# A change to a kernel

A Trainium2 kernel in raw Bass. Each change is traced through the code before it is run; then its result is given, and at the end why.

## The inputs

From the reference program:

~~~python
D_MODEL = 2048
BATCH = 1
SEQ = 256
DEPTH = 1
N_MEM = 256
BRANCH_W = 1024
N_BRANCH = 3
CHUNK = 128
SG_GROUPS = 8
SG_GROUP_W = BRANCH_W // SG_GROUPS
SSM_GROUP_W = 16
SSM_GROUPS = BRANCH_W // SSM_GROUP_W
SSM_STATE = 64
XA_HEADS = 4
XA_HEAD_DIM = BRANCH_W // XA_HEADS
N_IN = 7 * BRANCH_W + N_BRANCH * D_MODEL
EPS = 1e-6
DT_MIN = 1e-3
DT_MAX = 1e-1
EIG_CLIP = 1e-4
N_MIXERS = 2
GRID_W = 64
N_HEADS = 16
HEAD_DIM = D_MODEL // N_HEADS
WIN_H_MAX = 8
WIN_W = 16
CONV_WIDTH = 31
D_FF = 4 * D_MODEL
N_CONV_LAYERS = (DEPTH + N_MIXERS - 1) // N_MIXERS
N_NA_LAYERS = DEPTH // N_MIXERS
NORM_EPS = 1e-5
_drawn_inputs = setup_inputs
def setup_inputs(seed=0):
    out = dict(first_inputs(seed))
    for name, value in second_inputs(seed + 1).items():
        if name != "x":
            out[name + "_2"] = value
    return out
def setup_inputs(seed=0):
    import zlib
    import numpy as np
    out = dict(_drawn_inputs(seed))
    spreads = {}
    factors = {'mem_norm_g': 8.0,
     'sg_ln_g': 18.998,
     'sg_ln_b': 64.0,
     'ssm_a_re': 64.0,
     'ssm_a_im': 27.88,
     'ssm_log_dt': 28.112,
     'ssm_b_re': 38.296,
     'ssm_b_im': 38.296,
     'ssm_c_re': 37.992,
     'ssm_c_im': 38.536,
     'glu_w': 16.614,
     'glu_b': 64.0,
     'norm_mix_g_2': 6.061,
     'norm_ffn_g_2': 3.997,
     'final_norm_g_2': 7.809,
     'conv_b_pw1_2': 6.134,
     'conv_b_dw_2': 10.161,
     'conv_ln_g_2': 5.571,
     'conv_ln_b_2': 6.591,
     'conv_b_pw2_2': 4.078,
     'sg_b': 3.342}
    for name, (base, spread) in spreads.items():
        noise = np.random.default_rng([zlib.crc32(name.encode()), seed]).standard_normal(out[name].shape)
        drawn = base * np.exp(spread * noise) if base else spread * noise
        out[name] = __import__('jax').numpy.asarray(drawn.astype(out[name].dtype))
    for name, factor in factors.items():
        out[name] = (out[name] * factor).astype(out[name].dtype)
    return out
~~~

## The kernel

This version passes the check below. Parts that the changes do not touch are left out, as marked.

~~~python
import math
from contextlib import ExitStack
import numpy as np
import concourse.bass as bass
from concourse import mybir
F32 = mybir.dt.float32
F32R = mybir.dt.float32r
I32 = mybir.dt.int32
ALU = mybir.AluOpType
ACT = mybir.ActivationFunctionType
AX = mybir.AxisListType.X
T = 256
RAW, WN = 7, 4
CH = 1024
MAGIC = 12582912.0
C_OFF = {}
_n = 0
for _name, _w in (("pre", 16), ("memg", 16), ("post", 16), ("glub", 8), ("d", 8), ("mix", 16), ("ffn", 16),
                  ("fin", 16), ("bpw1", 32), ("bdw", 16), ("lng", 16), ("lnb", 16), ("bpw2", 16),
                  ("glng", 8), ("glnb", 8), ("wdw", 496), ("are", 32), ("aim", 32), ("ldt", 32), ("iota", 16)):
    C_OFF[_name] = (_n, _w)
    _n += _w
NCONST = _n
class Job:
    def __init__(self, stage, t, kind, name, idx, nch):
        self.stage, self.t, self.kind, self.name, self.idx, self.nch = stage, t, kind, name, idx, nch
        self.banks, self.before, self.members = [], [], ()
        self.end = self.half = self.comb = self.evac = self.col = self.grp = 0
        self.tells = False
# ... lines 30 to 86 left out
    def one(stage, t, kind, name, idx, nch):
        group(Job(stage, t, kind, name, idx, nch))
# ... lines 89 to 141 left out
ON_PE = (4, 7, 10, 13, 14, 15)
ON_DVE = [t for t in range(16) if t not in ON_PE]
STEP, JOBS = plan()
NC = len(STEP)
ENDED = {}
# ... lines 147 to 149 left out
AT = {(j.stage, j.t): j for j in JOBS}
def end(stage, t):
    return AT[stage, t].end
def first(stage, t=0):
    return next(c for c in range(NC) if STEP[c][0] is AT[stage, t])
P1, P1_END = first("p1g"), end("cv", 15)
def ended(c, stage):
    return next((j for j in ENDED.get(c, ()) if j.stage == stage), None)
PLAIN = {c for c in range(NC) if STEP[c][0].kind == "C"}
ON_POOL = {c for c in range(4, 32, 2)} | (set(range(P1, P1_END + 12)) - set(range(P1_END, P1_END + 3)) -
                                             PLAIN)
LOW_V, LOW_G, HIGH = {}, {}, {}
# ... lines 162 to 165 left out
RX = 5
MEM_SQ, MEM_R = 17, 23
MEM_N = 26
S5_SET, S5_SIN, S5_STEP = 50, 67, 5
BIAS = 36
S5 = 81
Q_ORDER = (3, 0, 1, 2)
LN_V, Z = 48, 55
ATT = 112
GELU, GELU_STEP = 168, 11
class Waits:
    def __init__(self, e):
        self.e, self.seen, self.n = e, {}, 0
    def wait_ge(self, sem, v):
        if self.seen.get(id(sem), 0) < v:
            self.e.wait_ge(sem, v)
            self.seen[id(sem)] = v
    def own(self):
        self.n += 1
        return 1
class HiLo:
    def __init__(self, both, n):
        self.hi, self.lo = both[:, 0:n, :], both[:, n:2 * n, :]
        self.both = both.rearrange("p (h n) t -> p h n t", h=2)
# ... lines 190 to 225 left out
TAPS = taps_plan()
PIVOT, NEXT = end("gt", 8) + 2, end("gt", 12) + 2
OUT, FFN = first("out"), first("up")
CENTRED = ((0, 4), (4, 4), (8, 4), (12, 1), (13, 2), (15, 1))
NORMED = ((0, 1), (1, 1)) + tuple((t, 2) for t in range(2, 16, 2))
NORMED_FOR = [next(n + 1 for n, (t, nt) in enumerate(NORMED) if t <= k < t + nt) for k in range(16)]
POST = end("out", 15)
HIGH_POST = range(POST + 3, POST + 11)
LN2 = P1_END
LAST_PAD = end("gt", 15)
HIGH_LN = range(LN2 + 4, LN2 + 10)
def hybrid(nc, a, out):
    with ExitStack() as ctx:
        _build(nc, a, out, ctx)
def _build(nc, a, out, ctx):
    def sem(name):
        return ctx.enter_context(nc.semaphore(name))
    ctx.enter_context(nc.sbuf_tensor("arena", [128, 212800 // 4], F32))
    base = 16512
    def at(name, off, n, dt=F32):
        return nc.alloc_sbuf_tensor_at(name, [128, n], dt, offset=base + off)[:, :]
    K1 = 1024
# ... lines 248 to 250 left out
    o_YX = o_YA + 16 * K1
    o_YB = o_YX + 16 * K1
    o_X = o_YB + 16 * K1
    o_M = o_X + 16 * K1
    o_F = o_M + 16 * K1
# ... lines 256 to 259 left out
    def tiles(name, off, n, dt=F32):
        return at(name, off, n * T, dt).rearrange("p (n t) -> p n t", t=T)
    def pair2(name, off):
        return at(name, off, 512).rearrange("p (r t) -> p r t", r=2)
    Hr = tiles("Hr", o_H, 32, F32R)
# ... lines 265 to 277 left out
    uT = tiles("uT", o_F + 8 * K1, 8)
    Bs = at("Bs", o_F + 16 * K1, 2048).rearrange("p (r t n) -> p r t n", r=2, t=8)
    Cs = at("Cs", o_F + 24 * K1, 2048).rearrange("p (r k n) -> p r k n", r=2, k=32)
    tab = at("tab", o_F + 32 * K1, 2048).rearrange("p (s w k n) -> p s w k n", s=2, w=2, k=32)
    sq0 = tiles("sq0", o_YB, 16)
    ang = at("ang", o_YB, 1024)
    angt = at("angt", o_YB + 4 * K1, 1024)
    ct = at("ct", o_YB + 8 * K1, 2048).rearrange("p (r k n) -> p r k n", r=2, k=32)
    sv = at("sv", o + 4 * K1, 512).rearrange("p (i n) -> p i n", n=32)
    wcs = [pair2(f"wcs{i}", o_YB + 2 * i * K1) for i in range(2)]
    wsc = pair2("wsc", o_YB + 4 * K1)
    wpt = pair2("wpt", o_YB + 6 * K1)
    wm1 = pair2("wm1", o_YB + 8 * K1)
    wm2 = pair2("wm2", o_YB + 10 * K1)
    wn = [pair2(f"wn{i}", o_YB + (12 + 2 * i) * K1) for i in range(2)]
    wn_early = [pair2(f"wnE{i}", o_YX + (12 + 2 * i) * K1) for i in range(2)]
    wn_late = [pair2(f"wnL{i}", o_X + (12 + 2 * i) * K1) for i in range(2)]
    sgw = at("sgw", o_F, 1024).rearrange("p (g t) -> p g t", g=8)
    sgb = at("sgb", o_F + 4 * K1, 1024).rearrange("p (g t) -> p g t", g=8)
    qT = tiles("qT", o_X, 8)
    KT = tiles("KT", o_X + 8 * K1, 8)
    vn = at("vn", o_M, 2048).rearrange("p (c n) -> p c n", c=2)
    zb = tiles("zb", o_M + 8 * K1, 8)
    pT = at("pT", o_YX, 512).rearrange("p (m t) -> p m t", m=2)
    F0 = tiles("F0", o_F, 16)
    upad = [at(f"upad{i}", o_F + 28 * K1 + i * 1152, 286) for i in range(4)]
    F1 = tiles("F1", o_YB, 16)
    fold = [tiles(f"fold{i}", o_F + (8 + 4 * i) * K1, 4) for i in range(2)]
    wide = [at(f"wide{i}", o_F + i * 1152, 288) for i in range(6)]
# ... lines 307 to 312 left out
    bank = [ctx.enter_context(nc.psum_tensor(f"bank{i}", [128, 512], F32))[:, :] for i in range(8)]
# ... lines 314 to 327 left out
    hb = small[:, 16:32]
    r_mem, r_x = Pb
    st = small[:, 32:64]
    mA = keep[0]
    def cv(name, i=0):
        off = C_OFF[name][0] + i
        return cst[:, off:off + 1]
    def cvs(name):
        off, width = C_OFF[name]
        return cst[:, off:off + width]
    rr = cvs("ldt")
    def states(tt, q):
        return wn[q] if q < 2 else (wn_early if tt < 4 else wn_late)[q - 2]
    S5_BANK = (3, 4, 5, 6)
    def row(ap):
        return ap.rearrange("p (o t) -> p o t", o=1)
    s_raw = [sem(f"s_raw{i}") for i in range(RAW)]
    s_cst0, s_cst, s_bc, s_sg, s_out = sem("s_cst0"), sem("s_cst"), sem("s_bc"), sem("s_sg"), sem("s_out")
    s_x = [sem(f"s_x{i}") for i in range(4)]
    s_mem = [sem(f"s_mem{i}") for i in range(4)]
    s_xa = [sem(f"s_xagain{i}") for i in range(4)]
    s_v, s_a, s_p = sem("s_v"), sem("s_a"), sem("s_p")
    s_hi, s_low_v, s_low_g, s_mm = sem("s_hi"), sem("s_low_v"), sem("s_low_g"), sem("s_mm")
    s_half, s_comb, s_evac = sem("s_half"), sem("s_comb"), sem("s_evac")
    s_sum, s_mean, s_eps, s_root, s_rstd = sem("s_sum"), sem("s_mean"), sem("s_eps"), sem("s_root"), sem("s_rstd")
    s_ones, s_id = sem("s_ones"), sem("s_id")
    s_x0h, s_x0l, s_xq = sem("s_x0h"), sem("s_x0l"), sem("s_xq")
    s_xn, s_hh, s_hl = sem("s_xn"), sem("s_hh"), sem("s_hl")
    s_mq, s_mn, s_mh, s_ml = sem("s_mq"), sem("s_mn"), sem("s_mh"), sem("s_ml")
    s_u = sem("s_u")
    s_ang, s_sin, s_s5 = sem("s_ang"), sem("s_sin"), sem("s_s5")
    s_tab, s_bu, s_m, s_n, s_n4, s_cy, s_s5y = (sem("s_tab"), sem("s_bu"), sem("s_m"), sem("s_n"), sem("s_n4"),
                                               sem("s_cy"), sem("s_s5y"))
    s_gq, s_gpoly, s_gth, s_gy, s_gph, s_gpl = (sem("s_gq"), sem("s_gpoly"), sem("s_gth"), sem("s_gy"),
                                                sem("s_gph"), sem("s_gpl"))
    s_glb, s_glt, s_glu = sem("s_glb"), sem("s_glt"), sem("s_glu")
    s_tril, s_wsum, s_bias = sem("s_tril"), sem("s_wsum"), sem("s_bias")
    s_vmean, s_vc, s_vsq, s_veps, s_vroot, s_vrstd, s_vn = (sem("s_vmean"), sem("s_vc"), sem("s_vsq"), sem("s_veps"),
                                                            sem("s_vroot"), sem("s_vrstd"), sem("s_vn"))
    s_zmm, s_z, s_zu = sem("s_zmm"), sem("s_z"), sem("s_zu")
    s_sil, s_gm, s_gh, s_gl = sem("s_sil"), sem("s_gm"), sem("s_gh"), sem("s_gl")
    s_gate, s_mg, s_mgh, s_mgl = sem("s_gate"), sem("s_mg"), sem("s_mgh"), sem("s_mgl")
    s_sc, s_max, s_exp, s_soft, s_tr, s_pt, s_pv, s_o = (sem("s_sc"), sem("s_max"), sem("s_exp"), sem("s_soft"),
                                                         sem("s_tr"), sem("s_pt"), sem("s_pv"), sem("s_o"))
    s_psq, s_f0, s_fsq, s_xsq = sem("s_psq"), sem("s_f0"), sem("s_fsq"), sem("s_xsq")
# ... lines 373 to 385 left out
    def kept(j):
        return None if j.kind == "C" else {"au": scr[2 * j.t % 4], "ag": scr[(2 * j.t + 1) % 4], "g0": scr[j.t % 4], "xg": scr[j.t % 4],
                "g2": scr[j.t % 2], "b2": scr[2 + j.t % 2], "g1": Xf[:, j.t % 16, :], "glu": scr[j.t % 4],
                "bg": scr[j.t % 4], "b1": scr[j.t % 4], "bx": uT[:, j.t % 8, :], "q": qT[:, j.t % 8, :],
                "k": KT[:, j.t % 8, :], "b0": Mf[:, j.t % 16, :], "out": scrB[j.t % 2], "a": scrB[2 * j.t % 8],
                "gt": scrB[(2 * j.t + 1) % 8], "up": scrB[j.t % 8]}[j.stage]
    def done(w, j):
        if j.grp:
            w.wait_ge(s_grp, j.grp)
        else:
            w.wait_ge(s_mm, j.end)
    def of(j):
        return bank[j.banks[0]][:, j.col:j.col + T]
    def slot(t):
        return bank[4 + t % 2][:, 0:T]
    def conv_done(w, ts):
        w.wait_ge(s_conv, sum(t <= max(ts) for t in ON_DVE))
        for t in ON_PE:
            if t in ts:
                w.wait_ge(s_evac, AT["cv", t].evac)
    def sync(e):
        w = Waits(e)
        def chunk(c):
            j, i = STEP[c]
            e.dma_start(raw[:, c % RAW, :], a[j.name][j.idx, i, :, :]).then_inc(s_raw[c % RAW], 16)
        def shift(t):
            i = ON_PE.index(t)
            w.wait_ge(s_pad, t + 1)
            e.dma_start(a["padded"][i, :, :], wide[i]).then_inc(s_away, 16)
            w.wait_ge(s_away, 16 * (i + 1))
            for r in range(4):
                e.dma_start(shifted[i][32 * r:32 * r + 32, :, :], a["padded"][i, :, :].rearrange(
                    "(g c) x -> c g x", g=4)[:, :, r:r + 284]).then_inc(s_shift[i % 3], 16)
# ... lines 419 to 429 left out
        for c in range(1, NC + 1):
# ... lines 431 to 443 left out
            if c in (10, 14):
                e.dma_start(Cs[:, c // 4 - 2, :, :], a["CT"][:, c // 4 - 2, :, :]).then_inc(s_bc, 16)
            if c == 16:
                e.dma_start(sgw[:, :, :], a["sgw"]).then_inc(s_sg, 16)
# ... lines 448 to 457 left out
    def gpsimd(e):
        w = Waits(e)
        def low(c):
            if c not in ON_POOL:
                return
            w.wait_ge(s_hi, HIGH[c])
            if c >= P1 + 3:
                w.wait_ge(s_rstd, 4)
            if c >= P1_END + 3:
                w.wait_ge(s_wide, 3)
            e.tensor_tensor(wl[:, c % RAW, :], raw[:, c % RAW, :], wh[:, c % WN, :].bitcast(F32),
                            ALU.subtract).then_inc(s_low_g, 1)
        def tables(n):
            k = n // 4 * 4 + Q_ORDER[n % 4]
            cs = wcs[n % 2]
            d, p = (x.rearrange("p r (a b) -> p r a b", a=16) for x in (cs, wpt))
            def sides(r, j):
                return (tab[:, 0, r, k, :][:, :, None].broadcast_to((128, 16, 16)),
                        tab[:, 1, j, k, :][:, None, :].broadcast_to((128, 16, 16)))
            w.wait_ge(s_s5, 1)
            if n >= 2:
                w.wait_ge(s_n, n - 1)
            e.tensor_tensor(d[:, 0, :, :], *sides(0, 0), ALU.mult)
            e.tensor_tensor(d[:, 1, :, :], *sides(1, 0), ALU.mult).then_inc(s_p, w.own())
            if n >= 1:
                w.wait_ge(s_tab, n)
            e.tensor_tensor(p[:, 0, :, :], *sides(0, 1), ALU.mult)
            e.tensor_tensor(p[:, 1, :, :], *sides(1, 1), ALU.mult).then_inc(s_p, w.own())
            w.wait_ge(s_p, w.n)
            e.tensor_tensor(cs[:, 0, :], cs[:, 0, :], wpt[:, 1, :], ALU.subtract)
            e.tensor_tensor(cs[:, 1, :], cs[:, 1, :], wpt[:, 0, :], ALU.add).then_inc(s_tab, 1)
        e.memset(ident, 0.0).then_inc(s_p, w.own())
        w.wait_ge(s_p, w.n)
        e.affine_select(out=ident, in_=ident, compare_op=ALU.not_equal, fill=1.0, base=0, pattern=[[-1, 128]],
                        channel_multiplier=1).then_inc(s_id, 1)
        for c in range(1, NC):
# ... lines 494 to 499 left out
            if c == OUT:
                w.wait_ge(s_tab, 32)
                e.memset(unit, 1.0).then_inc(s_unit, 1)
            if c == P1 + 10:
# ... lines 504 to 510 left out
    def scalar(e):
        w = Waits(e)
        def high(c):
            if c in PLAIN:
                return
            w.wait_ge(s_raw[c % RAW], 16 * (c // RAW + 1))
            if c >= WN:
                w.wait_ge(s_mm, c - WN + 1)
            e.activation(wh[:, c % WN, :], raw[:, c % RAW, :], ACT.Copy).then_inc(s_hi, 1)
        def root(n, dst):
            w.wait_ge(s_eps, n)
            e.activation(dst, dst, ACT.Sqrt).then_inc(s_root, 1)
        def half(j, dst, **kw):
            w.wait_ge(s_mm, j.end)
            e.activation(dst, bank[j.banks[0]][:, T:2 * T], ACT.Copy, **kw).then_inc(s_half, 1)
        def gated(j, n, pair, **kw):
            s = kept(j)
            w.wait_ge(s_comb, j.comb)
            e.activation(s, s, ACT.Silu).then_inc(s_sil, 1)
            w.wait_ge(s_gm, n + 1)
            e.activation(pair.hi[:, j.t, :], s, ACT.Copy, **kw).then_inc(s_gh, 1)
        def evac(j):
# ... lines 533 to 561 left out
            elif j.stage in ("g0", "g2", "g1"):
# ... lines 563 to 570 left out
                else:
                    w.wait_ge(s_gm, 16)
                    w.wait_ge(s_o, 8)
                    if t >= 12:
                        w.wait_ge(s_cy, 8)
                half(j, kept(j))
                w.wait_ge(s_comb, j.comb)
# ... lines 578 to 580 left out
                half(j, Mf[:, t, :])
            elif j.stage == "b2":
                w.wait_ge(s_gl, 16)
                if t >= 2:
                    w.wait_ge(s_mg, 16 + t - 1)
                half(j, kept(j))
            elif j.stage == "xg":
                w.wait_ge(s_mg, 16)
                if t >= 4:
                    w.wait_ge(s_gl, 8 + t - 3)
                half(j, kept(j))
                w.wait_ge(s_o, 8)
                gated(j, 8 + t, yx)
            elif j.stage == "glu":
                w.wait_ge(s_mg, 32)
                if t >= 4:
                    w.wait_ge(s_glu, t - 3)
                half(j, kept(j))
                w.wait_ge(s_glb, t + 1)
                e.activation(kept(j), kept(j), ACT.Tanh).then_inc(s_glt, 1)
            elif j.stage == "bg":
                w.wait_ge(s_glu, 8)
                if t >= 4:
                    w.wait_ge(s_gl, 16 + t - 3)
                half(j, kept(j))
                w.wait_ge(s_cy, 8)
                gated(j, 16 + t, yb, scale=0.25)
            elif j.stage == "b1":
# ... lines 609 to 612 left out
            elif j.stage == "out":
                if t == 0:
                    e.preload_act_table(ACT.Sqrt)
                w.wait_ge(s_gm, 24)
                w.wait_ge(s_cy, 8)
                w.wait_ge(s_o, 8)
                if t >= 2:
# ... lines 620 to 668 left out
        def softmax(c):
            h, i = divmod(c - ATT, 12)
            n, s = 2 * h + i // 5, i // 5
            if i < 10 and i % 5 == 1:
                w.wait_ge(s_max, n + 1)
                w.wait_ge(s_s5, 1)
                e.activation(Pb[s], bank[7][:, 0:T], ACT.Exp, bias=stat[:, 4 * s:4 * s + 1],
                             accum_out=stat[:, 4 * s + 1:4 * s + 2]).then_inc(s_exp, 1)
            elif i < 10 and i % 5 == 4:
                w.wait_ge(s_tr, n + 1)
                w.wait_ge(s_mm, end("v", 1))
                e.activation(pT[:, :, s * 128:s * 128 + 128], bank[7][:, 256:512].rearrange("p (m t) -> p m t", m=2),
                             ACT.Copy).then_inc(s_pt, 1)
            elif i >= 10:
                n = 2 * h + i - 10
                w.wait_ge(s_pv, n + 1)
                e.activation(qT[:, n, :], bank[7][:, 0:T], ACT.Copy).then_inc(s_o, 1)
        def norm_v(c):
# ... lines 687 to 702 left out
        def gelu(c):
            t, i = divmod(c - GELU, GELU_STEP)
            s = Pb[t % 2]
            if i == 0:
                w.wait_ge(s_s5y, t + 1)
                w.wait_ge(s_tr, 8)
                if t >= 2:
                    w.wait_ge(s_gy, t - 1)
                e.activation(s, uT[:, t, :], ACT.Square).then_inc(s_gq, 1)
            elif i == 2:
                w.wait_ge(s_gpoly, t + 1)
                e.activation(s, s, ACT.Tanh, scale=math.sqrt(2 / math.pi)).then_inc(s_gth, 1)
            elif i == 4:
                w.wait_ge(s_gy, t + 1)
                w.wait_ge(s_mm, end("b0", 15))
                e.activation(gp.hi[:, t, :], uT[:, t, :], ACT.Copy, scale=0.5).then_inc(s_gph, 1)
        def out_first(t):
            j = AT["out", t]
            w.wait_ge(s_comb, j.comb)
            if t >= 2:
                w.wait_ge(s_psum, t - 1)
            e.activation(scrB[2 + t % 2], kept(j), ACT.Square).then_inc(s_psq, 1)
            e.activation(F0[:, t, :], kept(j), ACT.Copy, scale=cv("post", t)).then_inc(s_f0, 1)
        def out_second(t):
            w.wait_ge(s_f0, t + 1)
            if t >= 2:
                w.wait_ge(s_fsum, t - 1)
            e.activation(scrB[4 + t % 2], F0[:, t, :], ACT.Square).then_inc(s_fsq, 1)
# ... lines 731 to 747 left out
        def conv_squares(n):
            t0, nt = CENTRED[n]
            w.wait_ge(s_ctr, n + 1)
            e.activation(F1[:, t0:t0 + nt, :], Mf[:, t0:t0 + nt, :], ACT.Square).then_inc(s_lsq, 1)
        def norm_conv():
            conv_squares(5)
            w.wait_ge(s_lneps, 1)
            e.activation(st[:, 10:12], st[:, 10:12], ACT.Sqrt).then_inc(s_lnroot, 1)
            e.preload_act_table(ACT.Silu)
            for n, (t0, nt) in enumerate(NORMED):
# ... lines 758 to 851 left out
    def vector(e):
        w = Waits(e)
        def low(c):
            if c in ON_POOL or c in PLAIN:
                return
            w.wait_ge(s_hi, HIGH[c])
            e.tensor_tensor(wl[:, c % RAW, :], raw[:, c % RAW, :], wh[:, c % WN, :].bitcast(F32),
                            ALU.subtract).then_inc(s_low_v, 1)
        def tree():
            n = 16
            while n > 2:
                n //= 2
                e.tensor_tensor(sq0[:, 0:n, :], sq0[:, 0:n, :], sq0[:, n:2 * n, :], ALU.add).then_inc(s_v, w.own())
                w.wait_ge(s_v, w.n)
            e.tensor_tensor(sq0[:, 0:1, :], sq0[:, 0:1, :], sq0[:, 1:2, :], ALU.add).then_inc(s_sum, 1)
        def rstd(n, dst, eps):
            w.wait_ge(s_mean, n)
            e.tensor_scalar(dst, bank[7][:, 0:T], eps, None, ALU.add).then_inc(s_eps, 1)
            w.wait_ge(s_root, n)
            e.reciprocal(dst, dst).then_inc(s_rstd, 1)
        def scaled(i, buf, gname, r, s_scaled, s_high, pair, s_low):
            if i < 8:
                e.scalar_tensor_tensor(buf[:, 2 * i, :], buf[:, 2 * i, :], cv(gname, 2 * i), r, ALU.mult, ALU.mult)
                e.scalar_tensor_tensor(buf[:, 2 * i + 1, :], buf[:, 2 * i + 1, :], cv(gname, 2 * i + 1), r, ALU.mult,
                                       ALU.mult).then_inc(s_scaled, 1)
            if i >= 2:
                u = 2 * i - 4
                w.wait_ge(s_high, i - 1)
                e.tensor_tensor(pair.lo[:, u:u + 2, :], buf[:, u:u + 2, :], pair.hi[:, u:u + 2, :].bitcast(F32),
                                ALU.subtract).then_inc(s_low, 1)
        def add_half(j, dst):
            w.wait_ge(s_half, j.half)
            e.tensor_tensor(dst, dst, bank[j.banks[0]][:, 0:T], ALU.add).then_inc(s_comb, 1)
        def gated(j, n, other, pair, scale=None):
            s = kept(j)
            w.wait_ge(s_sil, n + 1)
            e.tensor_tensor(s, s, other, ALU.mult).then_inc(s_gm, 1)
            w.wait_ge(s_gh, n + 1)
            w.wait_ge(s_gm, n + 1)
            if scale is None:
                e.tensor_tensor(pair.lo[:, j.t, :], s, pair.hi[:, j.t, :].bitcast(F32), ALU.subtract).then_inc(s_gl, 1)
            else:
                e.scalar_tensor_tensor(pair.lo[:, j.t, :], s, scale, pair.hi[:, j.t, :].bitcast(F32), ALU.mult,
                                       ALU.subtract).then_inc(s_gl, 1)
        def evac(j):
            t, bk = j.t, bank[j.banks[0]]
            if j.stage == "bx":
                add_half(j, uT[:, t, :])
                w.wait_ge(s_comb, j.comb)
                w.wait_ge(s_rstd, 1)
                e.tensor_tensor(uT[:, t, :], uT[:, t, :], r_x, ALU.mult).then_inc(s_u, 1)
            elif j.stage == "q":
                w.wait_ge(s_half, j.half)
# ... lines 905 to 925 left out
            elif j.stage in ("b2", "b1"):
                n = (16 if j.stage == "b2" else 32) + t + 1
                gate = kept(AT["g2" if j.stage == "b2" else "g1", t])
                add_half(j, kept(j))
                w.wait_ge(s_comb, j.comb)
                w.wait_ge(s_gate, n)
                e.scalar_tensor_tensor(kept(j), gate, 1.0, kept(j), ALU.add, ALU.mult).then_inc(s_v, w.own())
                w.wait_ge(s_v, w.n)
                w.wait_ge(s_mg, n - 16)
                e.tensor_tensor(Mf[:, t, :], Mf[:, t, :], kept(j), ALU.add).then_inc(s_mg, 1)
            elif j.stage == "xg":
                add_half(j, kept(j))
                if t >= 4:
                    w.wait_ge(s_cy, 4)
                gated(j, 8 + t, qT[:, t, :], yx)
            elif j.stage == "glu":
                add_half(j, kept(j))
                w.wait_ge(s_comb, j.comb)
                e.tensor_scalar(kept(j), kept(j), cv("glub", t), 0.5, ALU.add, ALU.mult).then_inc(s_glb, 1)
                w.wait_ge(s_glt, t + 1)
                w.wait_ge(s_gph, t + 1)
                e.scalar_tensor_tensor(uT[:, t, :], kept(j), 1.0, uT[:, t, :], ALU.add, ALU.mult).then_inc(s_glu, 1)
            elif j.stage == "bg":
                add_half(j, kept(j))
                w.wait_ge(s_glu, t + 1)
# ... lines 951 to 956 left out
                taps(("before", j.end))
# ... lines 958 to 989 left out
            elif j.stage == "p2":
# ... lines 991 to 997 left out
                e.scalar_tensor_tensor(h2.lo[:, t, :], Xf[:, t, :], cv("ffn", t), h2.hi[:, t, :].bitcast(F32), ALU.mult,
                                       ALU.subtract).then_inc(s_h2l, 1)
                w.wait_ge(s_fq, t + 1)
                if t == 0:
# ... lines 1002 to 1005 left out
            elif j.stage == "up":
# ... lines 1007 to 1015 left out
                e.tensor_tensor(hid.lo[:, t % 16, :], s, hid.hi[:, t % 16, :].bitcast(F32),
                                ALU.subtract).then_inc(s_hidl, 1)
            elif j.stage == "dn":
                x = Xf[:, t % 16, :]
# ... lines 1020 to 1030 left out
        TWO_PI = 2 * math.pi
# ... lines 1032 to 1034 left out
        def reduce_angle(x, t):
            w.wait_ge(s_v, w.n)
            e.tensor_scalar(t, x, 1 / TWO_PI, MAGIC, ALU.mult, ALU.add).then_inc(s_v, w.own())
            w.wait_ge(s_v, w.n)
            e.tensor_scalar(t, t, -MAGIC, None, ALU.add).then_inc(s_v, w.own())
            yield
            for c in (c1, c2, c3):
                w.wait_ge(s_v, w.n)
                e.scalar_tensor_tensor(x, t, -c, x, ALU.mult, ALU.add).then_inc(s_v, w.own())
            yield
        def vexp(dst, x, t1, t2):
# ... lines 1046 to 1061 left out
            for i, c in enumerate((1 / 720, 1 / 120, 1 / 24, 1 / 6, 0.5, 1.0)):
                w.wait_ge(s_v, w.n)
                e.scalar_tensor_tensor(dst, dst, c, x, ALU.add, ALU.mult).then_inc(s_v, w.own())
                if i == 0:
                    e.tensor_tensor(t1, t1, t2, ALU.subtract).then_inc(s_v, w.own())
                if i == 3:
                    yield
# ... lines 1069 to 1077 left out
        V = lambda i: sv[:, i, :]
# ... lines 1079 to 1108 left out
        def s5_scales():
# ... lines 1110 to 1126 left out
            e.tensor_tensor(V(13), V(13), V(14), ALU.add).then_inc(s_v, w.own())
            e.tensor_tensor(V(15), V(15), V(0), ALU.subtract).then_inc(s_v, w.own())
            w.wait_ge(s_v, w.n)
            e.tensor_tensor(V(13), V(13), V(11), ALU.mult).then_inc(s_v, w.own())
# ... lines 1131 to 1135 left out
            w.wait_ge(s_v, w.n)
            e.tensor_tensor(ct[:, 0, :, :], Cs[:, 0, :, :], ci, ALU.mult).then_inc(s_v, w.own())
            yield
            w.wait_ge(s_v, w.n)
            e.tensor_tensor(Cs[:, 0, :, :], Cs[:, 0, :, :], cr, ALU.mult).then_inc(s_v, w.own())
            e.tensor_tensor(ct[:, 1, :, :], Cs[:, 1, :, :], ci, ALU.mult).then_inc(s_v, w.own())
            yield
            w.wait_ge(s_v, w.n)
            e.tensor_tensor(Cs[:, 1, :, :], Cs[:, 1, :, :], cr, ALU.mult).then_inc(s_v, w.own())
            yield
            e.tensor_tensor(Cs[:, 0, :, :], Cs[:, 0, :, :], ct[:, 1, :, :], ALU.subtract).then_inc(s_v, w.own())
            yield
            w.wait_ge(s_v, w.n)
            e.tensor_scalar(rr, V(7), 1.0, None, ALU.mult).then_inc(s_v, w.own())
            e.scalar_tensor_tensor(Cs[:, 1, :, :], Cs[:, 1, :, :], -1.0, ct[:, 0, :, :], ALU.mult,
                                   ALU.subtract).then_inc(s_s5, 1)
        def s5_main(c):
            n, i = divmod(c - S5, S5_STEP)
            tt, q = n // 4, Q_ORDER[n % 4]
            k, bv = 4 * tt + q, bank[S5_BANK[q]].rearrange("p (r t) -> p r t", r=2)
            cb = wcs[n % 2][:, 0:1, :].broadcast_to((128, 2, T))
            sb = wcs[n % 2][:, 1:2, :].broadcast_to((128, 2, T))
            if i == 1:
                if n >= 5 and n % 4 == 1:
                    s5_out(tt - 1)
                w.wait_ge(s_bu, tt + 1)
                w.wait_ge(s_tab, n + 1)
                w.wait_ge(s_s5, 1)
                if n >= 1:
                    w.wait_ge(s_n4, n)
                e.tensor_tensor(wm1, bv, cb, ALU.mult).then_inc(s_v, w.own())
                e.tensor_tensor(wm2, bv, sb, ALU.mult).then_inc(s_m, 1)
            elif i == 2:
                w.wait_ge(s_m, n + 1)
                e.tensor_tensor(wm1[:, 0, :], wm1[:, 0, :], wm2[:, 1, :], ALU.add).then_inc(s_v, w.own())
                e.tensor_tensor(wm1[:, 1, :], wm1[:, 1, :], wm2[:, 0, :], ALU.subtract).then_inc(s_v, w.own())
                rb = rr[:, k:k + 1].broadcast_to((128, T))
                w.wait_ge(s_v, w.n - 1)
                e.tensor_tensor_scan(wsc[:, 0, :], rb, wm1[:, 0, :], 0.0, ALU.mult, ALU.add).then_inc(s_v, w.own())
                w.wait_ge(s_v, w.n - 1)
                e.tensor_tensor_scan(wsc[:, 1, :], rb, wm1[:, 1, :], 0.0, ALU.mult, ALU.add).then_inc(s_v, w.own())
            elif i == 3:
                w.wait_ge(s_v, w.n)
                e.tensor_tensor(wm1, wsc, cb, ALU.mult).then_inc(s_v, w.own())
                e.tensor_tensor(wm2, wsc, sb, ALU.mult).then_inc(s_n, 1)
            elif i == 4:
                w.wait_ge(s_n, n + 1)
                w.wait_ge(s_cy, tt)
                if tt >= 4:
                    w.wait_ge(s_sc, 8)
                else:
                    w.wait_ge(s_mm, end("v", 1))
                st = states(tt, q)
                e.tensor_tensor(st[:, 0, :], wm1[:, 0, :], wm2[:, 1, :], ALU.subtract).then_inc(s_v, w.own())
                e.tensor_tensor(st[:, 1, :], wm1[:, 1, :], wm2[:, 0, :], ALU.add).then_inc(s_n4, 1)
        def s5_out(t):
            w.wait_ge(s_cy, t + 1)
            e.scalar_tensor_tensor(uT[:, t, :], uT[:, t, :], cv("d", t), bank[6][:, 0:T], ALU.mult,
                                   ALU.add).then_inc(s_s5y, 1)
        def gelu(c):
            t, i = divmod(c - GELU, GELU_STEP)
            s, y = Pb[t % 2], uT[:, t, :]
            if i == 1:
                w.wait_ge(s_gq, t + 1)
                e.tensor_scalar(s, s, 0.044715, 1.0, ALU.mult, ALU.add).then_inc(s_v, w.own())
                w.wait_ge(s_v, w.n)
                w.wait_ge(s_s5y, t + 1)
                e.tensor_tensor(s, s, y, ALU.mult).then_inc(s_gpoly, 1)
            elif i == 3:
                w.wait_ge(s_gth, t + 1)
                e.scalar_tensor_tensor(y, s, 1.0, y, ALU.add, ALU.mult).then_inc(s_gy, 1)
            elif i == 4:
                w.wait_ge(s_gph, t + 1)
                w.wait_ge(s_gy, t + 1)
                e.scalar_tensor_tensor(gp.lo[:, t, :], y, 0.5, gp.hi[:, t, :].bitcast(F32), ALU.mult,
                                       ALU.subtract).then_inc(s_gpl, 1)
        def norm_v(c):
            if c == LN_V:
# ... lines 1214 to 1229 left out
        def bias_row(c):
            if c == BIAS:
                w.wait_ge(s_cst, 16)
                e.tensor_scalar(cvs("glnb"), cvs("glnb"), 2048.0, None, ALU.mult).then_inc(s_v, w.own())
                w.wait_ge(s_v, w.n)
            elif c in (BIAS + 2, BIAS + 4):
                h = (c - BIAS) // 2 - 1
                w.wait_ge(s_wsum, h + 1)
                w.wait_ge(s_sg, 32)
                for g in range(4 * h, 4 * h + 4):
                    e.scalar_tensor_tensor(sgb[:, g, :], bank[7][:, (g % 4) * 128:(g % 4) * 128 + 128], cv("glnb", g),
                                           sgb[:, g, :], ALU.mult, ALU.add).then_inc(s_bias, 1)
# ... lines 1242 to 1254 left out
        def softmax(c):
            h, i = divmod(c - ATT, 12)
            n, s = 2 * h + i // 5, i // 5
            mx, sm = stat[:, 4 * s:4 * s + 1], stat[:, 4 * s + 1:4 * s + 2]
            if i < 10 and i % 5 == 1:
                w.wait_ge(s_sc, n + 1)
                e.reduce_max(mx, bank[7][:, 0:T], AX).then_inc(s_v, w.own())
                w.wait_ge(s_v, w.n)
                e.tensor_scalar(mx, mx, -1.0, None, ALU.mult).then_inc(s_max, 1)
            elif i < 10 and i % 5 == 2:
                w.wait_ge(s_exp, n + 1)
                e.reciprocal(sm, sm).then_inc(s_v, w.own())
                w.wait_ge(s_v, w.n)
                e.tensor_scalar(Pb[s], Pb[s], sm, None, ALU.mult).then_inc(s_soft, 1)
        def out_first(t):
            w.wait_ge(s_psq, t + 1)
            if t == 0:
                e.tensor_scalar(keep[0], scrB[2], 1.0, None, ALU.mult).then_inc(s_psum, 1)
            else:
                w.wait_ge(s_psum, t)
                e.tensor_tensor(keep[0], keep[0], scrB[2 + t % 2], ALU.add).then_inc(s_psum, 1)
# ... lines 1276 to 1292 left out
        def across(v, n, s_done):
            e.tensor_tensor(dg[:, n:n + 2, :], ident[:, None, :].broadcast_to((128, 2, 128)),
                            v[:, :, None].broadcast_to((128, 2, 128)), ALU.mult).then_inc(s_done, 1)
        def post(c):
# ... lines 1297 to 1322 left out
            def x1a(t):
                w.wait_ge(s_wide, 1)
                w.wait_ge(s_f0, t + 1)
                e.tensor_tensor(half6, F0[:, t, :], bank[6][:, 0:T], ALU.mult).then_inc(s_v, w.own())
            def x1(t):
                w.wait_ge(s_v, w.n)
                e.tensor_tensor(Xf[:, t, :], Xf[:, t, :], half6, ALU.add).then_inc(s_v, w.own())
# ... lines 1330 to 1335 left out
            for t in range(16):
# ... lines 1337 to 1347 left out
                e.tensor_tensor(h1.lo[:, t, :], slot(t), h1.hi[:, t, :].bitcast(F32),
                                ALU.subtract).then_inc(s_h1l, 1)
            for i in range(4):
                e.memset(upad[i], 0.0).then_inc(s_v, w.own())
# ... lines 1352 to 1373 left out
        def centre(n):
            t0, nt = CENTRED[n]
            m = Mf[:, t0:t0 + nt, :]
            w.wait_ge(s_mA, 1)
            conv_done(w, range(t0, t0 + nt))
            e.tensor_tensor(m, m, row(mA).broadcast_to((128, nt, T)), ALU.subtract).then_inc(s_ctr, 1)
        def norm_conv():
            m, sq = st[:, 14:16], st[:, 16:18]
            mm, rs, mr = st[:, 8:10], st[:, 10:12], st[:, 12:14]
            centre(5)
            w.wait_ge(s_lnm, 1)
            e.tensor_scalar(st[:, 14:18], bank[7][:, 0:4], 1.0, None, ALU.mult).then_inc(s_v, w.own())
            w.wait_ge(s_v, w.n)
            e.tensor_tensor(mm, m, m, ALU.mult).then_inc(s_v, w.own())
            w.wait_ge(s_v, w.n)
            e.scalar_tensor_tensor(rs, sq, 1e-5, mm, ALU.add, ALU.subtract).then_inc(s_lneps, 1)
            w.wait_ge(s_lnroot, 1)
            e.reciprocal(rs, rs).then_inc(s_v, w.own())
# ... lines 1392 to 1394 left out
            e.tensor_tensor(dg, ident[:, None, :].broadcast_to((128, 4, 128)),
                            st[:, 10:14][:, :, None].broadcast_to((128, 4, 128)), ALU.mult).then_inc(s_dg, 1)
            def times(n):
                t0, nt = NORMED[n]
                f = Mf[:, t0:t0 + nt, :]
                w.wait_ge(s_wide, 3)
                w.wait_ge(s_ctr, 6)
                w.wait_ge(s_lsq, 6)
                e.tensor_tensor(f, f, row(bank[6][:, 0:T]).broadcast_to((128, nt, T)),
                                ALU.mult).then_inc(s_v, w.own())
            def low_part(n):
                t0, nt = NORMED[n]
                w.wait_ge(s_cph, n + 1)
                e.tensor_tensor(cp.lo[:, t0:t0 + nt, :],
                                bank[4 + n % 2][:, 0:nt * T].rearrange("p (n t) -> p n t", n=nt),
                                cp.hi[:, t0:t0 + nt, :].bitcast(F32), ALU.subtract).then_inc(s_cpl, 1)
            times(0)
            for n, (t0, nt) in enumerate(NORMED):
                f = Mf[:, t0:t0 + nt, :]
                w.wait_ge(s_v, w.n)
                e.tensor_tensor(f, f, row(bank[6][:, T:2 * T]).broadcast_to((128, nt, T)),
                                ALU.subtract).then_inc(s_lns, 1)
                if n + 1 < len(NORMED):
                    times(n + 1)
# ... lines 1419 to 1422 left out
        for i in range(4):
            for t in range(4 * i, 4 * i + 4):
                w.wait_ge(s_x0h, t + 1)
                e.scalar_tensor_tensor(hp0.lo[:, t, :], Xf[:, t, :], cv("pre", t), hp0.hi[:, t, :].bitcast(F32),
                                       ALU.mult, ALU.subtract).then_inc(s_x0l, 1)
            if i < 3:
                low(i)
# ... lines 1430 to 1434 left out
        for c in range(1, NC + 1):
# ... lines 1436 to 1474 left out
            if j is not None:
# ... lines 1476 to 1478 left out
                e.scalar_tensor_tensor(mgp.lo[:, t, :], Mf[:, t, :], 0.5, mgp.hi[:, t, :].bitcast(F32), ALU.mult,
                                       ALU.subtract).then_inc(s_mgl, 1)
            if ended(c - 2, "out") and c < POST:
                out_second(ended(c - 2, "out").t)
# ... lines 1483 to 1518 left out
    def tensor(e):
        w = Waits(e)
        ACTS = {"bx": (hp0, s_x0l, 1, 0), "q": (hp, s_hl, 2, 0), "av": (hp, s_hl, 2, 0), "k": (mp, s_ml, 2, 0),
# ... lines 1522 to 1527 left out
        def ready(per, k):
            return k // per + 1 if per else NORMED_FOR[k]
# ... lines 1530 to 1609 left out
        def stats(src, col, first_part=False):
            for h in range(2):
                ins = e.matmul(bank[7][:, col + h:col + h + 1], src[:, h * 128:h * 128 + 128], ones[:, 0:1],
                               start=first_part and h == 0, stop=False, skip_group_check=True)
            return ins
        def mean(src):
            w.wait_ge(s_ones, 1)
            e.matmul(bank[7][:, 0:T], ones, src, start=True, stop=True).then_inc(s_mean, 1)
        def bu(tt):
            w.wait_ge(s_u, tt + 1)
            w.wait_ge(s_bc, 64)
            w.wait_ge(s_evac, AT["v", 1].evac)
            w.wait_ge(s_m, 4 * tt)
            w.wait_ge(s_s5y, tt - 1)
            for r in range(2):
                for q in range(4):
                    ins = e.matmul(bank[S5_BANK[q]][:, r * T:(r + 1) * T], Bs[32 * q:32 * q + 32, r, tt, :],
                                   uT[32 * q:32 * q + 32, tt, :], start=True, stop=True)
            ins.then_inc(s_bu, 1)
        def cy(tt):
            w.wait_ge(s_n4, 4 * tt + 4)
            w.wait_ge(s_s5, 1)
            w.wait_ge(s_m, min(4 * tt + 5, 32))
            for r in range(2):
                for q in range(4):
                    ins = e.matmul(bank[6][32 * q:32 * q + 32, 0:T], Cs[:, r, 4 * tt + q, :], states(tt, q)[:, r, :],
                                   start=r == 0, stop=r == 1)
            ins.then_inc(s_cy, 1)
        def softmax(c):
            h, i = divmod(c - ATT, 12)
            n, s = 2 * h + i // 5, i // 5
            if i < 10 and i % 5 == 0:
                w.wait_ge(s_comb, AT["k", 7].comb)
                w.wait_ge(s_z, 4)
                if n > 0:
                    w.wait_ge(s_pt, n)
                    w.wait_ge(s_o, 2 * h)
                for d in range(2):
                    ins = e.matmul(bank[7][:, 0:T], qT[:, 2 * h + d, s * 128:s * 128 + 128], KT[:, 2 * h + d, :],
                                   start=d == 0, stop=d == 1)
                ins.then_inc(s_sc, 1)
            elif i < 10 and i % 5 == 4:
                w.wait_ge(s_soft, n + 1)
                w.wait_ge(s_id, 1)
                for m in range(2):
                    ins = e.transpose(bank[7][:, 256 + m * 128:256 + m * 128 + 128], Pb[s][:, m * 128:m * 128 + 128],
                                      ident)
                ins.then_inc(s_tr, 1)
            elif i >= 10:
                n = 2 * h + i - 10
                w.wait_ge(s_evac, AT["v", 1].evac)
                w.wait_ge(s_pt, 2 * h + 2)
                w.wait_ge(s_o, n)
                for m in range(2):
                    ins = e.matmul(bank[7][:, 0:T], Vn[:, m, n * 128:n * 128 + 128], pT[:, m, :], start=m == 0,
                                   stop=m == 1)
                ins.then_inc(s_pv, 1)
        def taps(c, j):
            w.wait_ge(s_raw[c % RAW], 16 * (c // RAW + 1))
            w.wait_ge(s_shift[j.idx % 3], 64 * (j.idx // 3 + 1))
            for m in range(8):
                for g in range(4):
                    n = 32 * (8 * g + m)
                    ins = e.matmul(bank[j.banks[0]][32 * g:32 * g + 32, 0:T], raw[:, c % RAW, n:n + 32],
                                   shifted[j.idx][:, g, 4 * m:4 * m + T], start=m == 0, stop=m == 7)
            ins.then_inc(s_mm, 1)
        def sum_of(bk, src, ts, first_part=False, last_part=False):
            for t in ts:
                ins = e.matmul(bank[bk][:, 0:T], ones, src[:, t, :], start=first_part and t == ts[0],
                               stop=last_part and t == ts[-1])
            return ins
        def sums_conv():
            w.wait_ge(s_mA, 1)
            w.wait_ge(s_ctr, 4)
            stats(Mf[:, 12, :], 0, first_part=True)
            w.wait_ge(s_lsq, 4)
            stats(F1[:, 12, :], 2)
            w.wait_ge(s_fold, 4)
            for t in range(2):
                stats(fold[0][:, t, :], 0)
        def norm_conv():
# ... lines 1691 to 1703 left out
            w.wait_ge(s_dg, 3)
            e.matmul(bank[6], unit, dg, start=True, stop=True).then_inc(s_wide, 1)
        for c in range(NC):
            if c == RX:
# ... lines 1708 to 1713 left out
            if c in (BIAS + 1, BIAS + 3):
# ... lines 1715 to 1717 left out
                if h == 1:
                    w.wait_ge(s_bias, 4)
                e.matmul(bank[7], ones, sgw[:, 4 * h:4 * h + 4, :], start=True, stop=True).then_inc(s_wsum, 1)
            if Z <= c < Z + 8 and (c - Z) % 2 == 0:
                i = (c - Z) // 2
# ... lines 1723 to 1742 left out
            if c == POST:
# ... lines 1744 to 1757 left out
                w.wait_ge(s_unit, 1)
                w.wait_ge(s_s5y, 8)
                w.wait_ge(s_dg, 1)
                e.matmul(bank[6][:, 0:T], unit, dg[:, 0:2, :], start=True, stop=True).then_inc(s_wide, 1)
                w.wait_ge(s_eps, 4)
                w.wait_ge(s_dg, 2)
                e.matmul(bank[7][:, T:2 * T], unit, dg[:, 2:4, :], start=True, stop=True).then_inc(s_wide, 1)
            if c == PIVOT:
                conv_done(w, range(4))
                w.wait_ge(s_eps, 4)
                sum_of(7, Mf, range(4), first_part=True, last_part=True).then_inc(s_piv, 1)
            if c == LN2 - 1:
                sums_conv()
# ... lines 1771 to 1781 left out
        def _(e):
            sync(e)
        @block.gpsimd
        def _(e):
            gpsimd(e)
        @block.scalar
        def _(e):
            scalar(e)
        @block.vector
        def _(e):
            vector(e)
        @block.tensor
        def _(e):
            tensor(e)
def kernel(**x):
# ... lines 1797 to 1799 left out
    def cols(v):
        return np.asarray(v).reshape(-1, 128).T
    def tilesT(w):
        k, n = w.shape
        return np.ascontiguousarray(w.reshape(k // 1024, 8, 128, n // 128, 128).transpose(3, 0, 2, 1, 4)
                                    .reshape(n // 128, k // 1024, 128, 1024))
    def tilesM(w):
        k, n = w.shape
        return np.ascontiguousarray(w.reshape(k // 256, 2, 128, n // 512, 512).transpose(3, 0, 2, 1, 4)
                                    .reshape(n // 512, k // 256, 128, 1024))
    def actT(v):
        return np.ascontiguousarray(v[0].reshape(256, 16, 128).transpose(2, 1, 0))
# ... lines 1812 to 1824 left out
    BT = np.zeros((128, 2, 8, 128), f)
    CT = np.zeros((128, 2, 32, 32), f)
# ... lines 1827 to 1833 left out
    CV = np.zeros((6, 1, 4, 32, 4, 8, 32), f)
# ... lines 1835 to 1859 left out
    aps = {k: nc.dram_tensor(f"in_{k}", v.shape, mybir.dt.from_np(v.dtype), kind="ExternalInput").ap()
           for k, v in arrays.items()}
    aps["padded"] = nc.dram_tensor("padded", (6, 128, 288), F32).ap()
    out = nc.dram_tensor("out_y", (128, 16, 256), F32, kind="ExternalOutput").ap()
# ... lines 1864 to 1868 left out
~~~

## The check

Each version is built for the chip and then run in the instruction-level simulator with its race detector on. The run must end, and the outputs must be finite and agree with the reference within bounds. A version can fail by a data race, a semaphore race, a deadlock, NaN or inf, wrong values, a read of memory that it has not written, or a refusal by the build. The simulator fills memory that was never written with NaN and refuses most reads of bytes that still belong to an earlier tile.

## Change 1, to the kernel above

~~~diff
--- before.py
+++ after.py
@@ -289,9 +289,10 @@
     wpt = pair2("wpt", o_YB + 6 * K1)
     wm1 = pair2("wm1", o_YB + 8 * K1)
     wm2 = pair2("wm2", o_YB + 10 * K1)
-    wn = [pair2(f"wn{i}", o_YB + (12 + 2 * i) * K1) for i in range(2)]
-    wn_early = [pair2(f"wnE{i}", o_YX + (12 + 2 * i) * K1) for i in range(2)]
-    wn_late = [pair2(f"wnL{i}", o_X + (12 + 2 * i) * K1) for i in range(2)]
+    by_cos, by_sin = [[pair2(f"turned_{name}{i}", at_k)
+                       for i, at_k in enumerate([o_YB + (12 + k) * K1] + [o_YX + (e + k) * K1 for e in early] +
+                                                [o_F + k * K1, o_X + (8 + k) * K1, o_X + (12 + k) * K1])]
+                      for name, k, early in (("c", 0, (2, 6, 12)), ("s", 2, (2, 8, 12)))]
     sgw = at("sgw", o_F, 1024).rearrange("p (g t) -> p g t", g=8)
     sgb = at("sgb", o_F + 4 * K1, 1024).rearrange("p (g t) -> p g t", g=8)
     qT = tiles("qT", o_X, 8)
@@ -337,7 +338,8 @@
         return cst[:, off:off + width]
     rr = cvs("ldt")
     def states(tt, q):
-        return wn[q] if q < 2 else (wn_early if tt < 4 else wn_late)[q - 2]
+        i = q if q == 0 or tt < 4 else q + 3
+        return by_cos[i], by_sin[i]
     S5_BANK = (3, 4, 5, 6)
     def row(ap):
         return ap.rearrange("p (o t) -> p o t", o=1)
@@ -356,8 +358,8 @@
     s_mq, s_mn, s_mh, s_ml = sem("s_mq"), sem("s_mn"), sem("s_mh"), sem("s_ml")
     s_u = sem("s_u")
     s_ang, s_sin, s_s5 = sem("s_ang"), sem("s_sin"), sem("s_s5")
-    s_tab, s_bu, s_m, s_n, s_n4, s_cy, s_s5y = (sem("s_tab"), sem("s_bu"), sem("s_m"), sem("s_n"), sem("s_n4"),
-                                               sem("s_cy"), sem("s_s5y"))
+    s_tab, s_bu, s_m, s_n, s_cy, s_s5y = (sem("s_tab"), sem("s_bu"), sem("s_m"), sem("s_n"), sem("s_cy"),
+                                         sem("s_s5y"))
     s_gq, s_gpoly, s_gth, s_gy, s_gph, s_gpl = (sem("s_gq"), sem("s_gpoly"), sem("s_gth"), sem("s_gy"),
                                                 sem("s_gph"), sem("s_gpl"))
     s_glb, s_glt, s_glu = sem("s_glb"), sem("s_glt"), sem("s_glu")
@@ -590,6 +592,8 @@
                     w.wait_ge(s_gl, 8 + t - 3)
                 half(j, kept(j))
                 w.wait_ge(s_o, 8)
+                if t >= 2:
+                    w.wait_ge(s_cy, 4)
                 gated(j, 8 + t, yx)
             elif j.stage == "glu":
                 w.wait_ge(s_mg, 32)
@@ -935,7 +939,7 @@
                 e.tensor_tensor(Mf[:, t, :], Mf[:, t, :], kept(j), ALU.add).then_inc(s_mg, 1)
             elif j.stage == "xg":
                 add_half(j, kept(j))
-                if t >= 4:
+                if t >= 2:
                     w.wait_ge(s_cy, 4)
                 gated(j, 8 + t, qT[:, t, :], yx)
             elif j.stage == "glu":
@@ -1161,37 +1165,35 @@
                 w.wait_ge(s_bu, tt + 1)
                 w.wait_ge(s_tab, n + 1)
                 w.wait_ge(s_s5, 1)
-                if n >= 1:
-                    w.wait_ge(s_n4, n)
                 e.tensor_tensor(wm1, bv, cb, ALU.mult).then_inc(s_v, w.own())
                 e.tensor_tensor(wm2, bv, sb, ALU.mult).then_inc(s_m, 1)
             elif i == 2:
                 w.wait_ge(s_m, n + 1)
                 e.tensor_tensor(wm1[:, 0, :], wm1[:, 0, :], wm2[:, 1, :], ALU.add).then_inc(s_v, w.own())
                 e.tensor_tensor(wm1[:, 1, :], wm1[:, 1, :], wm2[:, 0, :], ALU.subtract).then_inc(s_v, w.own())
+            elif i == 3:
                 rb = rr[:, k:k + 1].broadcast_to((128, T))
                 w.wait_ge(s_v, w.n - 1)
                 e.tensor_tensor_scan(wsc[:, 0, :], rb, wm1[:, 0, :], 0.0, ALU.mult, ALU.add).then_inc(s_v, w.own())
                 w.wait_ge(s_v, w.n - 1)
                 e.tensor_tensor_scan(wsc[:, 1, :], rb, wm1[:, 1, :], 0.0, ALU.mult, ALU.add).then_inc(s_v, w.own())
-            elif i == 3:
+            elif i == 4:
                 w.wait_ge(s_v, w.n)
-                e.tensor_tensor(wm1, wsc, cb, ALU.mult).then_inc(s_v, w.own())
-                e.tensor_tensor(wm2, wsc, sb, ALU.mult).then_inc(s_n, 1)
-            elif i == 4:
-                w.wait_ge(s_n, n + 1)
                 w.wait_ge(s_cy, tt)
                 if tt >= 4:
+                    w.wait_ge(s_pv, 8)
                     w.wait_ge(s_sc, 8)
                 else:
                     w.wait_ge(s_mm, end("v", 1))
-                st = states(tt, q)
-                e.tensor_tensor(st[:, 0, :], wm1[:, 0, :], wm2[:, 1, :], ALU.subtract).then_inc(s_v, w.own())
-                e.tensor_tensor(st[:, 1, :], wm1[:, 1, :], wm2[:, 0, :], ALU.add).then_inc(s_n4, 1)
+                sc, ss = states(tt, q)
+                e.tensor_tensor(sc, wsc, cb, ALU.mult).then_inc(s_v, w.own())
+                e.tensor_tensor(ss, wsc, sb, ALU.mult).then_inc(s_n, 1)
         def s5_out(t):
             w.wait_ge(s_cy, t + 1)
             e.scalar_tensor_tensor(uT[:, t, :], uT[:, t, :], cv("d", t), bank[6][:, 0:T], ALU.mult,
-                                   ALU.add).then_inc(s_s5y, 1)
+                                   ALU.add).then_inc(s_v, w.own())
+            w.wait_ge(s_v, w.n)
+            e.tensor_tensor(uT[:, t, :], uT[:, t, :], bank[6][:, T:2 * T], ALU.subtract).then_inc(s_s5y, 1)
         def gelu(c):
             t, i = divmod(c - GELU, GELU_STEP)
             s, y = Pb[t % 2], uT[:, t, :]
@@ -1627,13 +1629,16 @@
                                    uT[32 * q:32 * q + 32, tt, :], start=True, stop=True)
             ins.then_inc(s_bu, 1)
         def cy(tt):
-            w.wait_ge(s_n4, 4 * tt + 4)
+            w.wait_ge(s_n, 4 * tt + 4)
             w.wait_ge(s_s5, 1)
             w.wait_ge(s_m, min(4 * tt + 5, 32))
-            for r in range(2):
+            for q in range(4):
+                e.matmul(bank[6][32 * q:32 * q + 32, T:2 * T], Cs[:, 0, 4 * tt + q, :], states(tt, q)[1][:, 1, :],
+                         start=True, stop=True)
+            for i, (r, by, part) in enumerate(((0, 0, 0), (1, 0, 1), (1, 1, 0))):
                 for q in range(4):
-                    ins = e.matmul(bank[6][32 * q:32 * q + 32, 0:T], Cs[:, r, 4 * tt + q, :], states(tt, q)[:, r, :],
-                                   start=r == 0, stop=r == 1)
+                    ins = e.matmul(bank[6][32 * q:32 * q + 32, 0:T], Cs[:, r, 4 * tt + q, :],
+                                   states(tt, q)[by][:, part, :], start=i == 0, stop=i == 2)
             ins.then_inc(s_cy, 1)
         def softmax(c):
             h, i = divmod(c - ATT, 12)
~~~

### Trace

1. The diff, in order.
 - `wn`, `wn_early`, `wn_late` are replaced by `by_cos` and `by_sin`, seven 2 KiB pairs each.
 - `states(tt, q)` now returns two pairs, with index `q` or `q + 3`.
 - `s_n4` is removed.
 - Scalar `xg`: `s_cy` 4 is awaited from `t >= 2`. Vector `xg`: the same wait moves from `t >= 4` to `t >= 2`.
 - `s5_main`: the `s_n4` wait goes, the scans move to i == 3, and the products move to i == 4, written straight into the state pairs. An `s_pv` 8 wait is added for `tt >= 4`.
 - `s5_out`: a second op subtracts `bank[6][:, T:2 * T]`.
 - `cy`: waits `s_n`, then issues 16 matmuls instead of 8, into both halves of bank 6.

2. Addresses.
 - `by_cos`: YB+12K, YX+2K, YX+6K, YX+12K, F+0, X+8K, X+12K.
 - `by_sin`: YB+14K, YX+4K, YX+10K, YX+14K, F+2K, X+10K, X+14K.
 - In YB, `wm2` ends at 12K, so there is no overlap with it. Within YX every pair is disjoint, and `pT` holds 0 to 2K. No total grows, because all pairs lie in existing regions.

3. Arithmetic. The old state was real = wsc0·cos − wsc1·sin and imaginary = wsc1·cos + wsc0·sin. The new main half sums C0·sc0 + C1·sc1 + C1·ss0, from `((0, 0, 0), (1, 0, 1), (1, 1, 0))`. The other half holds C0·ss1, and `s5_out` subtracts it. The values agree.

4. PSUM bits in `cy`. Does the second `start=True` in the same bank and quadrant break a group? The T:2T matmul is a complete group of one. The later start at 0:T clears bits, not data, as the Trainium skill's PSUM page states, and nothing accumulates in T:2T afterwards. The next two matmuls add at 0:T, whose bits are set. This is correct.

5. Bank 6 is also `S5_BANK[3]`. With `Q_ORDER` starting at 3, n = 4tt+4 reads both halves of it at i == 1. `w.wait_ge(s_m, min(4 * tt + 5, 32))` covers both halves before `cy(tt)` writes. `bu(tt)` waits `s_s5y` tt−1, which is now incremented by the last read of bank 6. Each Vector op has one PSUM input. Closed.

6. Does dropping `s_n4` expose `wm1`, `wm2` or `wsc`? For n=0, i == 3: the first scan waits `w.n - 1` (the add) and the second waits past the subtract. Unrelated `own()` calls in between only raise that value. i == 4 waits `w.n`, so both scans are complete before n=1 rewrites `wm1`. `wsc` is rewritten by n=1's scan after `wait_ge(s_m, 2)`, met by an instruction issued after the `ss` product. The Vector queue is strict FIFO, so `ss` has finished. `tables(n)` waits `s_n` n−1, which now follows the last read of `wcs`. Closed.

7. State reuse. At tt=1, n=5, `wait_ge(s_cy, 1)` protects YB+12K. `cy(0)` waits `s_n` 4, which comes after all four `ss` products, with `sc` earlier on the same queue. Closed.

8. Early pairs against `xg`. `yx.hi` tile t lies at YX+t K and `yx.lo` at YX+8K+t K, taking `yx` as the YX region (its definition is left out). t=0 and 1 touch 0–2K and 8–10K, where no pair lies. t=2 to 7 touch 2–8K and 10–16K, and both engines now await `s_cy` 4. The s5 op for n=15 is at c = 81+75+4 = 160. The position of the `xg` jobs is in the omitted `plan`, so no cycle can be shown. The memory activations that used YX are covered by `s_mm >= end("v", 1)`.

9. Late pair at F+0..4K against `sgw`. Its first write is at n=18, c=175, behind `s_sc` 8 and `s_pv` 8. The score matmuls waited `s_z` 4, so the spatial matmuls that read `sgw` are done. The location of `Vn` is left out; `s_pv` 8 ends its reads in any case. `out` waits `s_cy` 8 before `F0` is written.

10. Late pairs at X+8K..16K against `KT`. `s_sc` 8 ends every read of `KT`. Closed for the earlier owner. Who writes these bytes next? `kept` gives `"g1": Xf[:, j.t % 16, :]`. `Xf` lies over `qT`/`KT` (its definition is left out, but the g1 branch waits `s_gm` 16 and `s_o` 8, the ends of the `qT` uses). Tile t is at X+t K.

11. The g1 branch on the Scalar engine reads `w.wait_ge(s_gm, 16)`, `w.wait_ge(s_o, 8)`, `if t >= 12: w.wait_ge(s_cy, 8)`, then `half(j, kept(j))`. The bound 12 matches the old `wn_late` at X+12K..16K exactly. The new pairs for q=2 start at X+8K: `by_cos[5]` is under tiles 8 and 9, `by_sin[5]` under tiles 10 and 11. The diff leaves the bound at 12, though it lowered the matching one in `xg`.

12. Does another wait order g1 tiles 8 to 11 after `cy(7)`?
 - `half` waits only `s_mm >= j.end`. Matmuls complete in order, so this helps only if `cy(7)` precedes that matmul on TensorE.
 - `gelu(7)` on Scalar at c = 168+77 = 245 waits `s_s5y` 8, but that covers only evacuations placed after it.
 - n=31 writes its q=2 pair at Vector c = 81+155+4 = 240, so `cy(7)` sits just past 240.
 - For g1, `plan` is omitted. A count from widths: five 16-chunk stages give 80 (S5 starts at 81). `au`, `ag`, `g0`, `b0` add 80, reaching 160 (attention ends at 159). `xg`, `g2`, `b2` add 64, reaching 224. g1 t then ends near 226+2t, so t=8 ends at 242 and t=9 at 244.
 - These evacuations fall in the window of `cy(7)`, with no semaphore stating the order. The exact chunk of the `cy` call is in omitted lines.

13. Weighing. Arithmetic, bank 6, the Vector scratch, YX and F close. The riskiest access is the Scalar write of `Xf` tiles 8 to 11 in g1 against the TensorE reads of `by_cos[5]`/`by_sin[5]` in `cy(7)`; its only printed guard begins at `t >= 12`. It would be harmless only if the omitted schedule puts `cy(7)` ahead of g1 tile 8's last matmul. The forecast is a data race there, ahead of any wrong values it would also cause.

Verdict before the run: it fails with a data race (chance of passing: 33 in 100).

### Result

The version failed with a data race.

~~~text
RaceCondition: Single-core race (core 0)
WRITE(Xf_54) without proper synchronization with prior op WRITE(turned_c5_87) which is DVE instruction #964, but this WRITE is only synchronized with DVE instructions through #963.
Prior Instruction I-7272 : DVE TensorTensor wait:S[s_v]>=330 out=[dt.float32@turned_c5_87_set:[[512, 128], [1, 512]]] in=[dt.float32@wsc_78_set:[[512, 128], [1, 512]], dt.float32@wcs1_77_set:[[512, 128], [0, 2], [1, 256]]] op=AluOpType.mult  update:S[s_v]++1
Current Instruction I-3300 : ACT Activation out=[dt.float32@Xf_54_set+2048:[[4096, 128], [1, 256]]] in=[dt.float32@bank1_set+256:[[512, 128], [1, 256]], 0, 1, 0] func=ActivationFunctionType.Copy  update:S[s_half]++1
~~~

## Trying a fix

Steps 10 to 13 found this fault. `Xf_54_set+2048` is tile 8, since a tile holds 256 elements; `turned_c5_87` is `by_cos[5]` at X+8K. The ACT Copy is `half` in g1, and its synchronization reaches DVE #963, one short of #964.

~~~diff
--- before.py
+++ after.py
@@ -574,5 +574,5 @@
                     w.wait_ge(s_gm, 16)
                     w.wait_ge(s_o, 8)
-                    if t >= 12:
+                    if t >= 8:
                         w.wait_ge(s_cy, 8)
                 half(j, kept(j))
~~~

With the bound at 8, `s_cy` 8 orders every g1 write over X+8K to X+16K after `cy(7)` and, through `s_n` 32, after the DVE products. Tiles 0 to 7 stay off the pairs. The new risk is a deadlock: Scalar now stops at tile 8, and left-out lines decide whether Vector or TensorE needs that evacuation before `cy(7)`. The counted positions, 240 for the last product and about 242 for tile 8, make that unlikely. Chance of passing: 80 in 100.

The patched version passed the check.

The pass confirms that `s_cy` 8 from tile 8 closes the race and that the run ends; the patched version was not run on a chip. It cures the fault without excess order, since tiles 8 to 11 all lie under the moved pairs. The pairs' addresses are the other place to mend. The deadlock estimate rested on the left-out `plan`.

## Why change 1 failed

A reused byte needs its next writer ordered after the last access of the previous owner; the message and the code give this rule. In the first kernel the late states began at X+12K, so the bound of 12 was exact. The Trainium skill's overview calls unsynchronised access to the same memory by independent engines a real hazard, so a chip could get a corrupted state or gate value.

The trace in hindsight. Steps 10 and 11 decided it, and they hold. Step 13 named the Scalar write against the reads in `cy(7)`; the message stops on an earlier access to the same bytes, Vector's product write, and the same missing wait left both open. The result settles step 12's doubt: no other wait orders tile 8 after #964. Step 12's chunk count from widths was a guess at `plan`. Step 8 assumed where `yx` lies, and step 9 leaned on left-out spatial lines. The patched version passed with only the bound lowered, and no run showed a second fault.

To carry over. When a change moves scratch buffers under other tiles of an aliased buffer, recompute from the new byte offsets every tile-index bound (here `if t >= 12`) that guards that buffer's next writer.
